# A change to a kernel

A Trainium2 kernel in raw Bass. Each change is traced through the code before it is run; then its result is given, and at the end why.

## The inputs

From the reference program:

~~~python
D_MODEL = 1024
BATCH = 1
SEQ = 1024
DEPTH = 2
BLOCK = 128
ROPE_THETA = 500000.0
ROPE_FRACTION = 4
EPS = 1e-6
CONV_CH = 512
CONV_K = 3
DIFF_HEADS = 4
DIFF_DK = 64
DIFF_DV = 128
SWA_Q_HEADS = 16
SWA_KV_HEADS = 4
SWA_HEAD_DIM = 64
SWA_WINDOW = 128
MEM_LEN = 256
XATTN_HEADS = 4
XATTN_HEAD_DIM = 128
N_GROUPS = 4
EXPERTS_PER_GROUP = 8
N_EXPERTS = N_GROUPS * EXPERTS_PER_GROUP
TOP_K = 2
EXPERT_HIDDEN = 512
A_IN = 3 * CONV_CH
DIFF_QK = DIFF_HEADS * 2 * DIFF_DK
B_IN = 2 * DIFF_QK + DIFF_HEADS * DIFF_DV
HYB_IN = A_IN + B_IN
HYB_OUT = CONV_CH + DIFF_HEADS * DIFF_DV
SWA_QW = SWA_Q_HEADS * SWA_HEAD_DIM
SWA_KVW = SWA_KV_HEADS * SWA_HEAD_DIM
SWA_IN = SWA_QW + 2 * SWA_KVW
XATTN_W = XATTN_HEADS * XATTN_HEAD_DIM
kernel_name = "hybrid_conv_diffattn_swa_sink_xmem_hmoe"
_drawn_inputs = setup_inputs
def setup_inputs(seed: int = 0) -> dict:
    key = jax.random.key(seed)
    ks = iter(jax.random.split(key, 32))
    n_even = (DEPTH + 1) // 2
    n_odd = DEPTH // 2
    f32 = jnp.float32
    def nrm(shape, scale):
        return jax.random.normal(next(ks), shape, f32) * scale
    def gain(shape):
        return 1.0 + 0.05 * jax.random.normal(next(ks), shape, f32)
    D = D_MODEL
    return {
        "x": nrm((BATCH, SEQ, D), 1.0),
        "mem": nrm((BATCH, MEM_LEN, D), 1.0),
        "mem_norm": gain((D,)),
        "mem_w_kv": nrm((D, 2 * XATTN_W), D ** -0.5),
        "norm_mix": gain((DEPTH, D)),
        "norm_xattn": gain((DEPTH, D)),
        "norm_ffn": gain((DEPTH, D)),
        "hyb_w_in": nrm((n_even, D, HYB_IN), D ** -0.5),
        "hyb_conv_w": nrm((n_even, CONV_K, CONV_CH), CONV_K ** -0.5),
        "diff_lambda": nrm((n_even, 4, DIFF_DK), 0.1),
        "diff_subln": gain((n_even, DIFF_DV)),
        "hyb_w_out": nrm((n_even, HYB_OUT, D), HYB_OUT ** -0.5),
        "swa_w_qkv": nrm((n_odd, D, SWA_IN), D ** -0.5),
        "swa_b_qkv": nrm((n_odd, SWA_IN), 0.02),
        "swa_sinks": nrm((n_odd, SWA_Q_HEADS), 0.5),
        "swa_w_out": nrm((n_odd, SWA_QW, D), SWA_QW ** -0.5),
        "swa_b_out": nrm((n_odd, D), 0.02),
        "xattn_w_q": nrm((DEPTH, D, XATTN_W), D ** -0.5),
        "xattn_w_o": nrm((DEPTH, XATTN_W, D), XATTN_W ** -0.5),
        "moe_w_group": nrm((DEPTH, D, N_GROUPS), D ** -0.5),
        "moe_b_group": nrm((DEPTH, N_GROUPS), 0.01),
        "moe_w_router": nrm((DEPTH, D, N_EXPERTS), D ** -0.5),
        "moe_b_router": nrm((DEPTH, N_EXPERTS), 0.01),
        "moe_w_gate_up": nrm((DEPTH, N_EXPERTS, D, 2 * EXPERT_HIDDEN), D ** -0.5),
        "moe_w_down": nrm((DEPTH, N_EXPERTS, EXPERT_HIDDEN, D), EXPERT_HIDDEN ** -0.5),
        "final_norm": gain((D,)),
    }
def setup_inputs(seed=0):
    import zlib
    import numpy as np
    out = dict(_drawn_inputs(seed))
    spreads = {}
    factors = {'norm_xattn': 3.13, 'swa_sinks': 5.827, 'moe_b_group': 3.819, 'moe_b_router': 3.401}
    for name, (base, spread) in spreads.items():
        noise = np.random.default_rng([zlib.crc32(name.encode()), seed]).standard_normal(out[name].shape)
        drawn = base * np.exp(spread * noise) if base else spread * noise
        out[name] = __import__('jax').numpy.asarray(drawn.astype(out[name].dtype))
    for name, factor in factors.items():
        out[name] = (out[name] * factor).astype(out[name].dtype)
    return out
~~~

## The kernel

This version passes the check below. Parts that the changes do not touch are left out, as marked.

~~~python
import math
from contextlib import ExitStack
import concourse.bass as bass
from concourse import mybir
P = 128
ALU = mybir.AluOpType
ACT = mybir.ActivationFunctionType
F32 = mybir.dt.float32
BF16 = mybir.dt.bfloat16
U32 = mybir.dt.uint32
I32 = mybir.dt.int32
AX = mybir.AxisListType.X
D = 1024
S = 1024
KD = D // P
NB = S // P
MEM = 256
MB = MEM // P
CONV_CH, DIFF_HEADS = 512, 4
SWA_KV = 4
XH = 4
NG, EPG, NE = 4, 8, 32
EH = 512
# ... lines 24 to 40 stand in the diff
            return ctx.enter_context(nc.sbuf_tensor(name, shape, dt))
        phase = []
        def sem(name, keep=False):
            s = nc.alloc_semaphore(name=name)
            if not keep:
                phase.append(s)
            return s
        credits = []
        def loop_sem(name, credit):
            s = sem(name)
            credits.append((s, credit))
            return s
        def give_credits(sp):
            for s, credit in credits:
                sp.sem_inc(s, credit)
            credits.clear()
# ... lines 57 to 61 left out
        hT = sb("hT", [P, KD, S])
        yT = sb("yT", [P, KD, S])
        W = sb("W", [P, 14336])
        prob = sb("prob", [P, 2048])
        probT = sb("probT", [P, 1024])
        qk = sb("qk", [P, 3, S])
        raw = sb("raw", [P, S])
        tmp = sb("tmp", [P, S])
        val = sb("val", [P, 1024])
        rope = sb("rope", [P, 2, S])
        memK = sb("memK", [P, XH, MEM])
        memV = sb("memV", [P, MB, XH * P])
        ident = sb("ident", [P, P])
        rot = sb("rot", [P, P])
        iota = sb("iota", [P, P])
        tok_id = sb("tok_id", [P, NB])
        ident_b = sb("ident_b", [P, P], BF16)
# ... lines 79 to 91 stand in the diff
        msq = sb("msq", [P, NB])
        rstd = sb("rstd", [P, NB])
        nmax = sb("nmax", [P, 2, 4])
        psum_ = sb("psum_", [P, 2, 4])
        rsum = sb("rsum", [P, 2, 4])
        ratio = sb("ratio", [P, 2])
        slots = raw[:, 0:NTT].bitcast(U32)
        pos_u = sb("pos_u", [P, 2, NB], U32)
        wgt = sb("wgt", [P, 2, NB])
# ... lines 101 to 107 stand in the diff
        pU = ctx.enter_context(nc.psum_tensor("pU", [P, 512], F32))
        h_dram = nc.dram_tensor("h_rows", [S, D], F32, kind="Internal").ap()
        y_dram = nc.dram_tensor("y_rows", [NT_MAX * TS, D], F32, kind="Internal").ap()
        slot = [W[:, 1024 * b:1024 * (b + 1)].rearrange("p (k n) -> p k n", k=KD) for b in range(6)]
        w_out = W[:, 6144:14336].rearrange("p (k n) -> p k n", k=KD)
        yflat = yT[:, :, :].rearrange("p k n -> p (k n)")
        s_const = sem("const_loaded", keep=True)
# ... lines 115 to 120 stand in the diff
            zero_rows = yflat[:, 4096:5120]
            lam1, lam2, lam3, lam4 = (sem(f"lambda_step{i}") for i in range(4))
            lraw = raw[:, 0:512].rearrange("p (a b) -> p a b", a=4)
            with nc.Block() as block:
                @block.sync
                def _(sp):
                    small = [
                        (ident[:], constants[:, C_ID:C_ID + P]), (rot[:], constants[:, C_R:C_R + P]),
                        (iota[:], constants[:, C_IOTA:C_IOTA + P]),
# ... lines 130 to 155 stand in the diff
                    nc.vector.tensor_copy(mask_b[:, 0, :], prob[:, 256:384])
                    nc.vector.memset(ones_b[:], 1.0)
                    nc.vector.memset(mhalf[:], -0.5)
                    nc.vector.tensor_tensor(tmp[:, 0:64], raw[:, 0:64], raw[:, 64:128], ALU.mult)
                    nc.vector.tensor_tensor(tmp[:, 64:128], raw[:, 128:192], raw[:, 192:256],
                                            ALU.mult).then_inc(lam1, 1)
                    dve.wait_ge(lam1, 1)
                    nc.vector.tensor_reduce(lamv[:, 0:2], tmp[:, 0:128].rearrange("p (a b) -> p a b", a=2),
                                            AX, ALU.add).then_inc(lam2, 1)
                    dve.wait_ge(lam3, 1)
                    nc.vector.tensor_tensor(lamv[:, 0:1], lamv[:, 3:4], lamv[:, 2:3],
                                            ALU.subtract).then_inc(lam4, 1)
                    dve.wait_ge(lam4, 1)
                    nc.vector.tensor_scalar(neg_lam[:], lamv[:, 0:1], -LAMBDA_INIT, None, ALU.add)
                    nc.vector.tensor_scalar(subln[:], subln[:], 1.0 - LAMBDA_INIT, None, ALU.mult)
# ... lines 171 to 178 stand in the diff
                def _(act):
                    act.wait_ge(zeroed, 1)
                    for t in range(NE, NT_MAX):
                        act.dma_start(y_dram[t * TS:(t + 1) * TS, :], zero_rows[0:TS, :]).then_inc(s_zero, 16)
                    act.wait_ge(lam2, 1)
                    nc.scalar.activation(lamv[:, 2:4], lamv[:, 0:2], ACT.Exp).then_inc(lam3, 1)
        def stream(name, nblk, src, gain, feed, kin=0, w_ready=None, bias=None, dst=hT, rows=False,
# ... lines 186 to 204 left out
            with nc.Block() as block:
                @block.sync
                def _(sp):
                    if final:
                        sp.dma_start(gbc, final_norm.partition_broadcast(P)).then_inc(gfin, 16)
                    if bias is not None:
                        sp.dma_start(bbc, bias.partition_broadcast(P)).then_inc(gfin, 16)
# ... lines 212 to 225 left out
                def _(pool):
# ... lines 227 to 304 left out
                def _(pe):
# ... lines 306 to 317 left out
                    for c in range(nblk):
                        if feed == "project":
                            if c >= 2:
                                pe.wait_ge(x_done, c - 1)
                            for h in range(2):
                                for k in range(kin):
                                    ins = nc.tensor.matmul((A, B)[c % 2][:, 512 * h:512 * h + 512],
                                                           yT[:, k, c * P:(c + 1) * P],
                                                           w_out[:, k, 512 * h:512 * h + 512],
                                                           start=(k == 0), stop=(k == kin - 1))
                                ins.then_inc(pr_done, 1)
                            if c and not final:
                                transposes(c - 1)
                        elif not final:
# ... lines 332 to 341 stand in the diff
                @block.tensor
                def _(pe):
                    pe.wait_ge(s_kv, 16)
                    for h in range(XH):
                        for k in range(KD):
                            ins = nc.tensor.matmul((A, B)[h // 2][:, 512 * (h % 2):512 * (h % 2) + MEM], w_out[:, k, h * P:(h + 1) * P],
# ... lines 348 to 355 left out
                def _(act):
                    for h in range(XH):
                        act.wait_ge(mm_done, h + 1)
                        nc.scalar.activation(memK[:, h, :], (A, B)[h // 2][:, 512 * (h % 2):512 * (h % 2) + MEM], ACT.Copy)
                    for m in range(MB):
                        act.wait_ge(mm_done, XH + m + 1)
                        nc.scalar.activation(memV[:, m, :], C[:, 512 * m:512 * m + 512], ACT.Copy)
        def hybrid():
# ... lines 364 to 366 left out
            w_loaded = [sem(f"hyb_w{b}_loaded") for b in range(6)]
            product = [sem(f"hyb_product{b}") for b in range(6)]
# ... lines 369 to 372 left out
            raw_done = sem("hyb_raw")
            swapped = sem("hyb_swapped")
            rope_step = sem("hyb_rope_step")
            v_copied = sem("hyb_v_copied")
            scored = sem("hyb_scores")
            maxed = sem("hyb_max")
            exped = sem("hyb_exp")
            ratio_step = sem("hyb_ratio_step")
            combined = sem("hyb_combined")
            turned0 = sem("hyb_probT_low")
            turned1 = sem("hyb_probT_high")
            copied0 = sem("hyb_probT_low_copied")
            copied1 = sem("hyb_probT_high_copied")
            weighed = sem("hyb_pv")
# ... lines 387 to 389 left out
            o_turned = sem("hyb_oT_psum")
# ... lines 391 to 396 left out
            with nc.Block() as block:
                @block.sync
                def _(sp):
                    with sp.Fori(0, 4) as j:
                        for b in range(6):
                            col = j * P + col0[b]
                            sp.wait_ge(product[b], j)
                            if col0[b] == 0:
                                sp.sem_inc(passed, 1)
                            sp.dma_start(slot[b], w_in[:, :, bass.ds(col, P)]).then_inc(w_loaded[b], 16)
                    sp.dma_start(w_out, hyb_w_out[0].rearrange("(k p) n -> p k n", p=P)).then_inc(s_wo[0], 16)
                @block.tensor
                def _(pe):
                    def project(j, b, pair):
                        pe.wait_ge(w_loaded[b], j * 16 + 16)
                        for n in range(2):
                            for k in range(KD):
                                ins = nc.tensor.matmul(pair[:, 512 * n:512 * n + 512], slot[b][:, k, :],
                                                       hT[:, k, 512 * n:512 * n + 512],
                                                       start=(k == 0), stop=(k == KD - 1))
                        ins.then_inc(product[b], 1)
                    def swap_halves():
                        for n in range(2):
                            ins = nc.tensor.matmul(C[:, 512 * n:512 * n + 512], rot[:],
                                                   raw[:, 512 * n:512 * n + 512], start=True, stop=True)
                        ins.then_inc(swapped, 1)
# ... lines 423 to 434 left out
                    def turn(j, n):
                        pe.wait_ge(combined, j * 8 + n + 1)
                        for b in range(n + 1):
                            ins = nc.tensor.transpose(C[:, b * P:(b + 1) * P], prob[:, b * P:(b + 1) * P], ident[:])
                            if b == min(n, 3):
                                ins.then_inc(turned0, 1)
                        if n > 3:
                            ins.then_inc(turned1, 1)
# ... lines 443 to 524 left out
                def _(pool):
                    with pool.Fori(0, 4) as j:
                        pool.wait_ge(sub_step, j * 4 + 3)
                        nc.gpsimd.tensor_tensor(rstd[:, :], msq[:, :], mhalf[:, :], ALU.pow).then_inc(sub_rstd, 1)
                @block.vector
                def _(dve):
                    with dve.Fori(0, 4) as j:
# ... lines 532 to 548 left out
                        for t in range(2):
                            dve.wait_ge(raw_done, j * 2 + t + 1)
                            nc.vector.tensor_tensor(qk[:, t, :], raw[:, :], rope[:, 0, :],
                                                    ALU.mult).then_inc(rope_step, 1)
                            if t == 0:
                                dve.wait_ge(o_stored, j * 2)
                            else:
                                dve.wait_ge(rope_step, j * 6 + 3)
                            dve.wait_ge(swapped, j * 2 + t + 1)
                            nc.vector.tensor_tensor(tmp[:, :], C, rope[:, 1, :], ALU.mult).then_inc(rope_step, 1)
                            dve.wait_ge(rope_step, j * 6 + 3 * t + 2)
                            nc.vector.tensor_tensor(qk[:, t, :], qk[:, t, :], tmp[:, :],
                                                    ALU.add).then_inc(rope_step, 1)
                        dve.wait_ge(rope_step, j * 6 + 6)
                        for n in range(NB):
                            w = (n + 1) * P
                            for m in range(2):
                                dve.wait_ge(scored, j * 16 + 2 * n + m + 1)
                                nc.vector.tensor_reduce(nmax[:, 0, m:m + 1], (A, B)[m][:, 0:w], AX, ALU.max,
                                                        negate=True).then_inc(maxed, 1)
                            dve.wait_ge(exped, j * 16 + 2 * n + 2)
                            dve.wait_ge(o_copied, j * 8 + n)
                            nc.vector.reciprocal(rsum[:, 0, 0:2], psum_[:, 0, 0:2]).then_inc(ratio_step, 1)
# ... lines 572 to 575 left out
                            nc.vector.scalar_tensor_tensor(prob[:, 0:w], prob[:, 1024:1024 + w], ratio[:, 0:1],
                                                           prob[:, 0:w], ALU.mult, ALU.add).then_inc(combined, 1)
                            if n > 3:
                                dve.wait_ge(turned1, j * 4 + n - 3)
                                dve.wait_ge(weighed, j * 8 + n)
                                nc.vector.tensor_copy(probT[:, 512:w], C[:, 512:w]).then_inc(copied1, 1)
                            dve.wait_ge(weighed, j * 8 + n + 1)
# ... lines 583 to 587 left out
                        nc.vector.tensor_reduce(ssum[:, :], osq, AX, ALU.add).then_inc(sub_step, 1)
                        dve.wait_ge(sub_step, j * 4 + 2)
                        nc.vector.tensor_scalar(msq[:, :], ssum[:, :], 1.0 / P, EPS, ALU.mult,
                                                ALU.add).then_inc(sub_step, 1)
# ... lines 592 to 597 stand in the diff
            product = [sem(name + f"_product{b}") for b in range(nproj)]
            raw_done = sem(name + "_raw")
            swapped = sem(name + "_swapped")
            rope_step = sem(name + "_rope_step")
            v_added = sem(name + "_v_added")
            scored = sem(name + "_scores")
            max_step = sem(name + "_max_step")
            maxed = sem(name + "_max")
            exped = sem(name + "_exp")
            sunk = sem(name + "_sink_difference")
            sunk_e = sem(name + "_sink_exp")
            recip_step = sem(name + "_recip_step")
            turned = sem(name + "_probT_psum")
            copied0 = sem(name + "_probT_low_copied")
            copied1 = sem(name + "_probT_high_copied")
            weighed = sem(name + "_pv")
            scaled = sem(name + "_o_scaled")
            o_turned = sem(name + "_oT_psum")
            o_stored = sem(name + "_oT_stored")
            s_bias = sem(name + "_v_bias_loaded")
            NS = n_steps
            ow = 64 if windowed else P
            vbias = val[:, 768:1024]
            if windowed:
                vv = val[:, 0:512].rearrange("p (n e) -> p n e", n=NB)
            osb = val[:, 512:768] if windowed else tmp[:, 0:512]
            PR = [prob[:, 0:1024].rearrange("p (r w) -> p r w", r=4),
                  prob[:, 1024:2048].rearrange("p (r w) -> p r w", r=4)]
            SC = [t.rearrange("p (r w) -> p r w", r=4) for t in (A, B)]
            def width(n):
                return P if windowed and n == 0 else 256
            with nc.Block() as block:
                @block.sync
                def _(sp):
                    if windowed:
                        sp.dma_start(vbias, swa_b_qkv[0, 1280:1536].partition_broadcast(P)).then_inc(s_bias, 16)
                    with sp.Fori(0, loops) as j:
                        for b in range(nproj):
                            sp.wait_ge(product[b], j)
# ... lines 637 to 650 left out
                    def project(j, b, pair):
                        pe.wait_ge(w_loaded[b], (j * 16 + 16) * (2 if windowed and b == 2 else 1))
                        for n in range(2):
                            for k in range(KD):
                                ins = nc.tensor.matmul(pair[:, 512 * n:512 * n + 512], slot[b][:, k, :],
                                                       hT[:, k, 512 * n:512 * n + 512],
                                                       start=(k == 0), stop=(k == KD - 1))
                        ins.then_inc(product[b], 1)
# ... lines 659 to 677 left out
                    def turn(j, n):
                        pe.wait_ge(exped, j * NS + n + 1)
                        nb = width(n) // P
                        for r in range(4):
                            for b in range(nb):
                                ins = nc.tensor.transpose(C[:, (2 * r + b) * P:(2 * r + b + 1) * P],
                                                          PR[n % 2][:, r, b * P:(b + 1) * P], ident[:])
                            if r % 2:
                                ins.then_inc(turned, 1)
# ... lines 687 to 701 left out
                    def turn_out(j, n):
                        pe.wait_ge(scaled, j * NS + n + 1)
                        pe.wait_ge(o_stored, j * NS + n)
                        for b in range(4 * ow // P):
                            ins = nc.tensor.transpose(pU[:, b * P:(b + 1) * P], osb[:, b * P:(b + 1) * P], ident[:])
                        ins.then_inc(o_turned, 1)
# ... lines 708 to 854 left out
            ld = sem(n_ + "_loaded")
# ... lines 856 to 903 left out
                def _(sp):
                    sp.dma_start(wr[:, :, 0:NG], moe_w_group[l].rearrange("(k p) n -> p k n", p=P)).then_inc(ld, 16)
                    sp.dma_start(wr[:, :, NG:NG + NE],
                                 moe_w_router[l].rearrange("(k p) n -> p k n", p=P)).then_inc(ld, 16)
                    sp.dma_start(rb[:, 0:NG], moe_b_group[l].partition_broadcast(P)).then_inc(ld, 16)
                    sp.dma_start(rb[:, NG:NG + NE], moe_b_router[l].partition_broadcast(P)).then_inc(ld, 16)
                    load_expert(sp, l, 0, 0, w_gu, w_dn, lambda: None, lambda: None)
# ... lines 911 to 932 left out
                def _(act):
                    act.wait_ge(ge1, 1)
                    nc.scalar.activation(gexp, gexp, ACT.Exp).then_inc(ge1, 1)
                    act.wait_ge(ge2, 1)
                    nc.scalar.activation(pe2, pe2, ACT.Exp).then_inc(ge2, 1)
# ... lines 938 to 1049 left out
        def experts(l, w_gu, w_dn):
# ... lines 1051 to 1072 left out
            with nc.Block() as block:
# ... lines 1074 to 1108 left out
                    def turn(i, count):
                        pe.wait_ge(gathered[i], count)
                        for h in range(2):
                            for b in range(4):
                                k = 4 * h + b
                                ins = nc.tensor.transpose(T[h][:, b * P:b * P + TS], xg[i][0:TS, k * P:(k + 1) * P],
                                                          ident[0:TS, 0:TS])
                            ins.then_inc(x_turned, 1)
# ... lines 1117 to 1142 left out
                def _(act):
                    n = rounds(act)
                    with act.Fori(1, n + 1) as r:
                        for u in range(2):
# ... lines 1147 to 1154 left out
                            nc.scalar.activation(ysb[u][0:TS, 0:512], Y[0][0:TS, :], ACT.Copy).then_inc(y0, 1)
# ... lines 1156 to 1159 left out
                    for u in range(2):
                        act.wait_ge(stored[u], n * 16 + 16)
                        act.sem_inc(passed, 1)
                @block.vector
                def _(dve):
                    def keep(done):
# ... lines 1166 to 1173 left out
                    with dve.Fori(1, rounds(dve) + 1) as r:
                        for u in range(2):
# ... lines 1176 to 1185 left out
                            nc.vector.tensor_copy(ysb[u][0:TS, 512:1024], Y[1][0:TS, :]).then_inc(y1, 1)
        def load_out_matrix(w, i):
            def go(sp):
                k = w.shape[0] // P
                sp.dma_start(w_out[:, 0:k, :], w.rearrange("(k p) n -> p k n", p=P)).then_inc(s_wo[i], 16)
# ... lines 1191 to 1201 stand in the diff
        def rows_cleared(sp):
            sp.wait_ge(s_zero, 16 * XT)
        stream("in0", NB, xs, 1, "load", preload=rows_cleared)
# ... lines 1205 to 1214 left out
        expert_w0 = [[sem(f"moe0_{w}_loaded{i}", keep=True) for i in range(2)] for w in ("gate_up", "down")]
        router(0, *expert_w0)
        end_phase()
        experts(0, *expert_w0)
# ... lines 1219 to 1226 stand in the diff
        short_attention("cross1", False, xattn_w_q[1].rearrange("(k p) n -> p k n", p=P),
                        load_out_matrix(xattn_w_o[1], 3), 2, XH)
        end_phase()
        stream("att1", NB, xs, 6, "project", kin=4, w_ready=s_wo[3], rows=True)
        end_phase()
        expert_w1 = [[sem(f"moe1_{w}_loaded{i}", keep=True) for i in range(2)] for w in ("gate_up", "down")]
# ... lines 1233 to 1242 left out
def shape_constants():
# ... lines 1244 to 1248 left out
    rope = np.zeros((P, 2, S), f)
# ... lines 1250 to 1258 left out
    c[:, C_ID:C_ID + P] = np.eye(P)
    c[:, C_R:C_R + P] = swap
    c[:, C_TRI:C_TRI + P] = r[:, None] < r[None, :]
    c[:, C_CAUSAL:C_CAUSAL + P] = np.where(r[None, :] > r[:, None], NEG, 0.0)
    c[:, C_PREV:C_PREV + P] = np.where(r[None, :] <= r[:, None], NEG, 0.0)
# ... lines 1264 to 1269 stand in the diff
    from concourse.bass_utils import run_bass_kernel_spmd as _run
    nc = _bacc.Bacc("TRN2", target_bir_lowering=False, num_devices=1)
# ... lines 1272 to 1277 stand in the diff
                                   kind="ExternalInput").ap())
    args.append(nc.dram_tensor("out_dram", (1, S, D), F32, kind="ExternalOutput").ap())
    build(nc, *args)
    r = _run(nc, [arrays], core_ids=[0])
    return r.results[0]["out_dram"]
~~~

## The check

Each version is built for the chip and then run in the instruction-level simulator with its race detector on. The run must end, and the outputs must be finite and agree with the reference within bounds. A version can fail by a data race, a semaphore race, a deadlock, NaN or inf, wrong values, a read of memory that it has not written, or a refusal by the build. The simulator fills memory that was never written with NaN and refuses most reads of bytes that still belong to an earlier tile.

## Change 1, to the kernel above

~~~diff
--- before.py
+++ after.py
@@ -24,17 +24,27 @@
 EPS = 1e-6
 NEG = -1.0e30
 LAMBDA_INIT = 0.8 - 0.6 * math.exp(-0.3 * 0)
-TS = 112
+TS = 128
 XT = 2 * S // TS
 NT_MAX = NE + XT
 NTT = NT_MAX + 2
 assert NE % 2 == 0 and XT % 2 == 0
 JT = -(-S // TS) - 1
 C_ID, C_R, C_TRI, C_CAUSAL, C_PREV, C_IOTA, C_TOK, C_ALL = 0, 128, 256, 384, 512, 640, 768, 776
+V_GAIN = 0
+V_CONV = V_GAIN + 7 * KD
+V_SUBLN = V_CONV + 3 * 4
+V_QB = V_SUBLN + 1
+V_KB = V_QB + 8
+V_LAM = V_KB + 2
+V_SINK = V_LAM + 256
+V_VB = V_SINK + 16
+V_ALL = V_VB + 256
+V_KEEP = V_LAM
 def build(nc, x, mem, mem_norm, mem_w_kv, norm_mix, norm_xattn, norm_ffn, hyb_w_in, hyb_conv_w,
           diff_lambda, diff_subln, hyb_w_out, swa_w_qkv, swa_b_qkv, swa_sinks, swa_w_out, swa_b_out,
           xattn_w_q, xattn_w_o, moe_w_group, moe_b_group, moe_w_router, moe_b_router,
-          moe_w_gate_up, moe_w_down, final_norm, rope_tables, constants, out):
+          moe_w_gate_up, moe_w_down, final_norm, rope_tables, constants, vectors, out):
     ctx = ExitStack()
     with ctx:
         def sb(name, shape, dt=F32):
@@ -79,13 +89,14 @@
         tri_b = sb("tri_b", [P, P], BF16)
         ones_b = sb("ones_b", [P, P], BF16)
         mask_b = sb("mask_b", [P, 2, P], BF16)
-        gains = sb("gains", [P, 7, KD])
-        conv_w = sb("conv_w", [P, 3, 4])
-        subln = sb("subln", [P, 1])
+        vecs = sb("vecs", [P, V_KEEP])
+        gains = vecs[:, V_GAIN:V_CONV].rearrange("p (g k) -> p g k", g=7)
+        conv_w = vecs[:, V_CONV:V_SUBLN].rearrange("p (t b) -> p t b", t=3)
+        subln = vecs[:, V_SUBLN:V_QB]
+        q_bias = vecs[:, V_QB:V_KB]
+        k_bias = vecs[:, V_KB:V_KEEP]
         neg_lam = sb("neg_lam", [P, 1])
         lamv = sb("lamv", [P, 4])
-        q_bias = sb("q_bias", [P, 8])
-        k_bias = sb("k_bias", [P, SWA_KV])
         sinks = sb("sinks", [P, 2, 16])
         mhalf = sb("mhalf", [P, NB])
         ssum = sb("ssum", [P, NB])
@@ -101,7 +112,7 @@
         tile_e = raw[:, 128:128 + NTT].bitcast(I32)
         nround = sb("nround", [P, 1], I32)
         icol = sb("icol", [P, 2], U32)
-        sinkx = sb("sinkx", [P, 2, 4])
+        sinkx = sb("sinkx", [P, 4, 4])
         pairs = [ctx.enter_context(nc.psum_tensor(f"pair{i}", [P, 1024], F32)) for i in range(3)]
         A, B, C = (t[:, :] for t in pairs)
         pO = ctx.enter_context(nc.psum_tensor("pO", [P, 512], F32))
@@ -115,6 +126,14 @@
         s_x = sem("x_loaded", keep=True)
         s_zero = sem("rows_cleared", keep=True)
         s_wo = [sem(f"out_weights_loaded{i}", keep=True) for i in range(4)]
+        s_mem = sem("memory_loaded", keep=True)
+        s_kv = sem("memory_weights_loaded", keep=True)
+        memx = yflat[:, 0:2048].rearrange("p (c n) -> p c n", c=MB)
+        memT = yflat[:, 2048:4096].rearrange("p (k n) -> p k n", k=KD)
+        def load_memory(sp):
+            for c in range(MB):
+                sp.dma_start(memx[:, c, :], mem[0, c * P:(c + 1) * P, :]).then_inc(s_mem, 16)
+            sp.dma_start(w_out, mem_w_kv.rearrange("(k p) n -> p k n", p=P)).then_inc(s_kv, 16)
         def setup():
             cast_done = sem("constants_cast")
             zeroed = sem("zero_rows_ready")
@@ -130,26 +149,19 @@
                         (tok_id[:], constants[:, C_TOK:C_TOK + NB]),
                         (prob[:, 0:384], constants[:, C_TRI:C_TRI + 384]),
                         (rope[:, :, :], rope_tables),
-                        (conv_w[:, :, :], hyb_conv_w[0].rearrange("j (b p) -> p j b", p=P)),
-                        (subln[:, :], diff_subln.rearrange("a p -> p a")),
-                        (raw[:, 0:256], diff_lambda[0].rearrange("a b -> (a b)").partition_broadcast(P)),
-                        (q_bias[:, :], swa_b_qkv[0, 0:1024].rearrange("(b p) -> p b", p=P)),
-                        (k_bias[0:64, :], swa_b_qkv[0, 1024:1280].rearrange("(b p) -> p b", p=64)),
-                        (k_bias[64:128, :], swa_b_qkv[0, 1024:1280].rearrange("(b p) -> p b", p=64)),
-                        (raw[:, 256:272], swa_sinks[0].partition_broadcast(P)),
+                        (vecs[:, :], vectors[:, 0:V_KEEP]),
+                        (raw[:, 0:272], vectors[:, V_LAM:V_VB]),
                     ]
-                    for i, g in enumerate([mem_norm, norm_mix[0], norm_xattn[0], norm_ffn[0],
-                                           norm_mix[1], norm_xattn[1], norm_ffn[1]]):
-                        small.append((gains[:, i, :], g.rearrange("(k p) -> p k", p=P)))
                     for dst, src in small:
-                        sp.dma_start(dst, src, allow_slow_non_contiguous=True).then_inc(s_const, 16)
-                    assert len(small) == 20
+                        sp.dma_start(dst, src).then_inc(s_const, 16)
+                    assert len(small) == 8
+                    load_memory(sp)
                     for c in range(NB):
                         sp.dma_start(xs[:, c, :], x[0, c * P:(c + 1) * P, :]).then_inc(s_x, 16)
                 @block.vector
                 def _(dve):
                     nc.vector.memset(zero_rows, 0.0).then_inc(zeroed, 1)
-                    dve.wait_ge(s_const, 320)
+                    dve.wait_ge(s_const, 128)
                     nc.vector.tensor_copy(ident_b[:], ident[:])
                     nc.vector.tensor_copy(tri_b[:], prob[:, 0:128])
                     nc.vector.tensor_copy(mask_b[:, 1, :], prob[:, 128:256])
@@ -171,8 +183,7 @@
                     nc.vector.tensor_scalar(q_bias[:], q_bias[:], 0.125, None, ALU.mult)
                     for row, sign in ((0, 1.0), (1, -1.0)):
                         ins = nc.vector.tensor_scalar(
-                            sinks[:, row, :].rearrange("p (g l i) -> p g l i", g=4, l=2),
-                            raw[:, 256:272].rearrange("p (g i l) -> p g l i", g=4, l=2), sign, None, ALU.mult)
+                            sinks[:, row, :], raw[:, 256:272], sign, None, ALU.mult)
                     ins.then_inc(cast_done, 1)
                     dve.wait_ge(cast_done, 1)
                 @block.scalar
@@ -332,10 +343,6 @@
                             transposes(c)
                     if feed == "project" and not final:
                         transposes(nblk - 1)
-        s_mem = sem("memory_loaded", keep=True)
-        s_kv = sem("memory_weights_loaded", keep=True)
-        memx = yflat[:, 0:2048].rearrange("p (c n) -> p c n", c=MB)
-        memT = yflat[:, 2048:4096].rearrange("p (k n) -> p k n", k=KD)
         def memory_kv():
             mm_done = sem("memkv_product")
             with nc.Block() as block:
@@ -592,6 +599,265 @@
                         dve.wait_ge(sub_rstd, j + 1)
                         nc.vector.tensor_tensor(ofull, ofull, rstd[:, :].unsqueeze(2).broadcast_to([P, NB, P]),
                                                 ALU.mult).then_inc(sub_step, 1)
+        def window_attention():
+            NBLK, NS = 6, 2 * NB
+            K_, V_ = 4, 5
+            w_loaded = [sem(f"win_w{b}_loaded") for b in range(NBLK)]
+            product = [loop_sem(f"win_product{b}", 1) for b in range(NBLK)]
+            vb_loaded = sem("win_v_bias_loaded")
+            raw_done = loop_sem("win_raw", 5)
+            swapped = loop_sem("win_swapped", 5)
+            rope_step = loop_sem("win_rope_step", 15)
+            v_added = loop_sem("win_v_added", 1)
+            scored = loop_sem("win_scores", NS)
+            max_step = loop_sem("win_max_step", NS)
+            maxed = loop_sem("win_max", NS)
+            sunk = loop_sem("win_sink_difference", NS)
+            exped = loop_sem("win_exp", NS)
+            sunk_e = loop_sem("win_sink_exp", NS)
+            summed = loop_sem("win_sum", NS)
+            inverted = loop_sem("win_reciprocal", NS)
+            turned0 = loop_sem("win_probT_psum_low", NS)
+            turned1 = loop_sem("win_probT_psum_high", NS)
+            copied0 = loop_sem("win_probT_low_copied", NS)
+            copied1 = loop_sem("win_probT_high_copied", NS)
+            weighed = loop_sem("win_pv", NS)
+            scaled = loop_sem("win_o_scaled", NS)
+            o_turned = loop_sem("win_oT_psum", NS)
+            o_stored = loop_sem("win_oT_stored", NS)
+            passed = sem("win_passed")
+            w_src = swa_w_qkv[0].rearrange("(k p) n -> p k n", p=P)
+            flat = [W[:, 1024 * b:1024 * (b + 1)] for b in range(6)]
+            Q = [qk[:, 0, :], qk[:, 1, :], qk[:, 2, :], flat[3]]
+            Kz = [flat[4], flat[5]]
+            vv = val[:, :].rearrange("p (n e) -> p n e", n=NB)
+            vbias = prob[:, 1024:1152]
+            osb = [tmp[:, 0:256], tmp[:, 256:512]]
+            PR = [prob[:, 1024 * i:1024 * (i + 1)].rearrange("p (r w) -> p r w", r=4) for i in range(2)]
+            SC = [t.rearrange("p (r w) -> p r w", r=4) for t in (A, B)]
+            cT = C.rearrange("p (r w) -> p r w", r=4)
+            pT = probT[:, :].rearrange("p (r w) -> p r w", r=4)
+            def width(s):
+                return P if s < 2 else 256
+            def at(j, s):
+                return j * NS + s + 1
+            with nc.Block() as block:
+                @block.sync
+                def _(sp):
+                    give_credits(sp)
+                    with sp.Fori(1, 3) as j:
+                        for b in range(NBLK):
+                            sp.wait_ge(product[(b + 3) % 6], j + 1 if b >= 3 else j)
+                            sp.sem_inc(passed, 1)
+                            if b == V_:
+                                sp.dma_start(slot[b % 3], w_src[:, :, bass.ds((j - 1) * P + 1280, P)]
+                                             ).then_inc(w_loaded[b], 16)
+                                sp.wait_ge(turned1, j * NS)
+                                sp.sem_inc(passed, 1)
+                                sp.dma_start(vbias, vectors[:, bass.ds((j - 1) * P + V_VB, P)]
+                                             ).then_inc(vb_loaded, 16)
+                            elif b == K_:
+                                sp.dma_start(slot[b % 3], w_src[:, :, bass.ds((j - 1) * P + 1024, P)]
+                                             ).then_inc(w_loaded[b], 16)
+                            else:
+                                for h in range(2):
+                                    sp.dma_start(slot[b % 3][:, :, 64 * h:64 * h + 64],
+                                                 w_src[:, :, bass.ds((j - 1) * 512 + 256 * h + 64 * b, 64)]
+                                                 ).then_inc(w_loaded[b], 16)
+                    load_out_matrix(swa_w_out[0], 2)(sp)
+                @block.tensor
+                def _(pe):
+                    def project(j, b):
+                        pe.wait_ge(w_loaded[b], j * (16 if b == K_ else 32))
+                        for n in range(2):
+                            for k in range(KD):
+                                ins = nc.tensor.matmul((A, B)[b % 2][:, 512 * n:512 * n + 512], slot[b % 3][:, k, :],
+                                                       hT[:, k, 512 * n:512 * n + 512],
+                                                       start=(k == 0), stop=(k == KD - 1))
+                        ins.then_inc(product[b], 1)
+                    def swap_halves(j, t):
+                        pe.wait_ge(raw_done, j * 5 + t + 1)
+                        pe.wait_ge(rope_step, j * 15 + 3 * t - 1)
+                        for n in range(2):
+                            ins = nc.tensor.matmul(C[:, 512 * n:512 * n + 512], rot[:],
+                                                   raw[:, 512 * n:512 * n + 512], start=True, stop=True)
+                        ins.then_inc(swapped, 1)
+                    def scores(j, s):
+                        n, g, w = s // 2, s % 2, width(s)
+                        pe.wait_ge(exped, at(j, s - 2))
+                        k0 = (n - 1) * P if n else 0
+                        for r in range(4):
+                            nc.tensor.matmul(SC[s % 2][:, r, 0:w], Q[r][:, n * P:(n + 1) * P],
+                                             Kz[g][:, k0:k0 + w], start=True, stop=False)
+                            ins = nc.tensor.matmul(SC[s % 2][:, r, 0:w], ident_b[:],
+                                                   mask_b[:, :, :].rearrange("p a b -> p (a b)")[:, 256 - w:256],
+                                                   start=False, stop=True)
+                        ins.then_inc(scored, 1)
+                    def turn(j, s):
+                        pe.wait_ge(exped, at(j, s))
+                        for r in range(4):
+                            if r == 0:
+                                pe.wait_ge(copied0, at(j, s - 1))
+                            if r == 2:
+                                pe.wait_ge(copied1, at(j, s - 1))
+                            for b in range(width(s) // P):
+                                ins = nc.tensor.transpose(cT[:, r, b * P:(b + 1) * P],
+                                                          PR[s % 2][:, r, b * P:(b + 1) * P], ident[:])
+                            if r % 2:
+                                ins.then_inc((turned0, turned1)[r // 2], 1)
+                    def weigh(j, s):
+                        n, g, nb = s // 2, s % 2, width(s) // P
+                        pe.wait_ge(scaled, at(j, s - 1))
+                        for r in range(4):
+                            if r % 2 == 0:
+                                pe.wait_ge((copied0, copied1)[r // 2], at(j, s))
+                            for b in range(nb):
+                                ins = nc.tensor.matmul(pO[:, r * 64:(r + 1) * 64], pT[:, r, b * P:(b + 1) * P],
+                                                       vv[:, n - nb + 1 + b, 64 * g:64 * g + 64],
+                                                       start=(b == 0), stop=(b == nb - 1))
+                        ins.then_inc(weighed, 1)
+                    def turn_out(j, s):
+                        pe.wait_ge(scaled, at(j, s))
+                        pe.wait_ge(o_stored, at(j, s - 1))
+                        for b in range(2):
+                            ins = nc.tensor.transpose(pU[:, b * P:(b + 1) * P],
+                                                      osb[s % 2][:, b * P:(b + 1) * P], ident[:])
+                        ins.then_inc(o_turned, 1)
+                    with pe.Fori(1, 3) as j:
+                        pe.wait_ge(exped, j * NS)
+                        pe.wait_ge(copied1, j * NS)
+                        pe.wait_ge(copied0, j * NS)
+                        project(j, 0)
+                        project(j, 1)
+                        for b in range(2, NBLK):
+                            swap_halves(j, b - 2)
+                            if b == V_:
+                                pe.wait_ge(w_loaded[V_], j * 16)
+                                pe.wait_ge(raw_done, j * 5 + 4)
+                                for n in range(NB):
+                                    for k in range(KD):
+                                        ins = nc.tensor.matmul(B[:, n * P:(n + 1) * P], hT[:, k, n * P:(n + 1) * P],
+                                                               slot[V_ % 3][:, k, :],
+                                                               start=(k == 0), stop=(k == KD - 1))
+                                ins.then_inc(product[V_], 1)
+                            else:
+                                project(j, b)
+                        swap_halves(j, 4)
+                        pe.wait_ge(rope_step, j * 15 + 15)
+                        pe.wait_ge(v_added, j + 1)
+                        scores(j, 0)
+                        scores(j, 1)
+                        for s in range(NS):
+                            turn(j, s)
+                            if s + 2 < NS:
+                                scores(j, s + 2)
+                            if s:
+                                turn_out(j, s - 1)
+                            weigh(j, s)
+                        turn_out(j, NS - 1)
+                @block.scalar
+                def _(act):
+                    def exps(j, s):
+                        w, i = width(s), s % 2
+                        act.wait_ge(maxed, at(j, s))
+                        act.wait_ge((turned0, turned1)[1], at(j, s - 2))
+                        act.wait_ge(inverted, at(j, s - 2))
+                        for r in range(4):
+                            ins = nc.scalar.activation(PR[i][:, r, 0:w], SC[i][:, r, 0:w], ACT.Exp,
+                                                       bias=nmax[:, i, r:r + 1], accum_out=psum_[:, i, r:r + 1])
+                        ins.then_inc(exped, 1)
+                        act.wait_ge(sunk, at(j, s))
+                        nc.scalar.activation(sinkx[:, 2 + i, :], sinkx[:, i, :], ACT.Exp).then_inc(sunk_e, 1)
+                    def store(j, s):
+                        act.wait_ge(o_turned, at(j, s))
+                        g, n = s % 2, s // 2
+                        nc.scalar.activation(yT[:, bass.ds(4 * (j - 1) + 2 * g, 2), n * P:(n + 1) * P],
+                                             pU[:, 0:256].rearrange("p (b n) -> p b n", b=2),
+                                             ACT.Copy).then_inc(o_stored, 1)
+                    with act.Fori(1, 3) as j:
+                        for t in range(5):
+                            act.wait_ge(product[t], j + 1)
+                            act.wait_ge(rope_step, j * 15 + 3 * t - 2)
+                            act.wait_ge(swapped, j * 5 + t)
+                            bias = k_bias[:, bass.ds(j - 1, 1)] if t == K_ else q_bias[:, bass.ds(4 * (j - 1) + t, 1)]
+                            nc.scalar.activation(raw[:, :], (A, B)[t % 2], ACT.Identity, bias=bias,
+                                                 scale=1.0 if t == K_ else 0.125).then_inc(raw_done, 1)
+                        act.wait_ge(v_added, j + 1)
+                        exps(j, 0)
+                        exps(j, 1)
+                        for s in range(NS):
+                            w = width(s)
+                            act.wait_ge(turned0, at(j, s))
+                            act.wait_ge(weighed, at(j, s - 1))
+                            nc.scalar.activation(pT[:, 0:2, 0:w], cT[:, 0:2, 0:w], ACT.Copy).then_inc(copied0, 1)
+                            if s:
+                                store(j, s - 1)
+                            if s + 2 < NS:
+                                exps(j, s + 2)
+                        store(j, NS - 1)
+                @block.vector
+                def _(dve):
+                    def maxima(j, s):
+                        w, i, g = width(s), s % 2, s % 2
+                        dve.wait_ge(scored, at(j, s))
+                        dve.wait_ge(exped, at(j, s - 2))
+                        nc.vector.tensor_reduce(nmax[:, i, :], SC[i][:, :, 0:w], AX, ALU.max,
+                                                negate=True).then_inc(max_step, 1)
+                        dve.wait_ge(max_step, at(j, s))
+                        nc.vector.tensor_tensor(nmax[:, i, :], nmax[:, i, :],
+                                                sinks[:, 1, bass.ds(8 * (j - 1) + 4 * g, 4)],
+                                                ALU.min).then_inc(maxed, 1)
+                        dve.wait_ge(maxed, at(j, s))
+                        dve.wait_ge(sunk_e, at(j, s - 2))
+                        nc.vector.tensor_tensor(sinkx[:, i, :], nmax[:, i, :],
+                                                sinks[:, 0, bass.ds(8 * (j - 1) + 4 * g, 4)],
+                                                ALU.add).then_inc(sunk, 1)
+                    nc.vector.memset(Kz[0][64:128, :], 0.0)
+                    nc.vector.memset(Kz[1][0:64, :], 0.0)
+                    with dve.Fori(1, 3) as j:
+                        for t in range(5):
+                            parts = [(Kz[0], 0, 64), (Kz[1], 64, 128)] if t == K_ else [(Q[t], 0, P)]
+                            dve.wait_ge(raw_done, j * 5 + t + 1)
+                            dve.wait_ge(scored, j * NS)
+                            for dst, lo, hi in parts:
+                                ins = nc.vector.tensor_tensor(dst[lo:hi, :], raw[lo:hi, :], rope[lo:hi, 0, :], ALU.mult)
+                            ins.then_inc(rope_step, 1)
+                            dve.wait_ge(swapped, j * 5 + t + 1)
+                            dve.wait_ge(rope_step, j * 15 + 3 * t)
+                            dve.wait_ge(o_turned, j * NS)
+                            nc.vector.tensor_tensor(tmp[:, :], C, rope[:, 1, :], ALU.mult).then_inc(rope_step, 1)
+                            dve.wait_ge(rope_step, j * 15 + 3 * t + 2)
+                            for dst, lo, hi in parts:
+                                ins = nc.vector.tensor_tensor(dst[lo:hi, :], dst[lo:hi, :], tmp[lo:hi, :], ALU.add)
+                            ins.then_inc(rope_step, 1)
+                        dve.wait_ge(product[V_], j + 1)
+                        dve.wait_ge(vb_loaded, j * 16)
+                        dve.wait_ge(weighed, j * NS)
+                        nc.vector.tensor_tensor(vv, B.rearrange("p (n e) -> p n e", n=NB),
+                                                vbias.unsqueeze(1).broadcast_to([P, NB, P]),
+                                                ALU.add).then_inc(v_added, 1)
+                        maxima(j, 0)
+                        maxima(j, 1)
+                        for s in range(NS):
+                            w, i = width(s), s % 2
+                            dve.wait_ge(exped, at(j, s))
+                            dve.wait_ge(sunk_e, at(j, s))
+                            nc.vector.tensor_tensor(psum_[:, i, :], psum_[:, i, :], sinkx[:, 2 + i, :],
+                                                    ALU.add).then_inc(summed, 1)
+                            dve.wait_ge(summed, at(j, s))
+                            nc.vector.reciprocal(rsum[:, i, :], psum_[:, i, :]).then_inc(inverted, 1)
+                            dve.wait_ge(turned1, at(j, s))
+                            dve.wait_ge(weighed, at(j, s - 1))
+                            nc.vector.tensor_copy(pT[:, 2:4, 0:w], cT[:, 2:4, 0:w]).then_inc(copied1, 1)
+                            if s + 2 < NS:
+                                maxima(j, s + 2)
+                            dve.wait_ge(weighed, at(j, s))
+                            dve.wait_ge(inverted, at(j, s))
+                            dve.wait_ge(o_turned, at(j, s - 2))
+                            nc.vector.tensor_tensor(osb[i].rearrange("p (r e) -> p r e", r=4),
+                                                    pO[:, 0:256].rearrange("p (r e) -> p r e", r=4),
+                                                    rsum[:, i, :].unsqueeze(2).broadcast_to([P, 4, 64]),
+                                                    ALU.mult).then_inc(scaled, 1)
         def short_attention(name, windowed, w_src, w_next, n_steps, loops):
             nproj = 4 if windowed else 1
             w_loaded = [sem(name + f"_w{b}_loaded") for b in range(nproj)]
@@ -1191,11 +1457,7 @@
             return go
         setup()
         end_phase()
-        def load_memory(sp):
-            for c in range(MB):
-                sp.dma_start(memx[:, c, :], mem[0, c * P:(c + 1) * P, :]).then_inc(s_mem, 16)
-            sp.dma_start(w_out, mem_w_kv.rearrange("(k p) n -> p k n", p=P)).then_inc(s_kv, 16)
-        stream("memory", MB, memx, 0, "load", dst=memT, preload=load_memory)
+        stream("memory", MB, memx, 0, "load", dst=memT)
         end_phase()
         memory_kv()
         end_phase()
@@ -1219,8 +1481,7 @@
         end_phase()
         stream("moe0_in", NB, xs, 4, "combine")
         end_phase()
-        short_attention("window", True, swa_w_qkv[0].rearrange("(k p) n -> p k n", p=P),
-                        load_out_matrix(swa_w_out[0], 2), NB, SWA_KV)
+        window_attention()
         end_phase()
         stream("mix1", NB, xs, 5, "project", kin=KD, w_ready=s_wo[2], bias=swa_b_out[0])
         end_phase()
@@ -1264,6 +1525,19 @@
     c[:, C_IOTA:C_IOTA + P] = r[None, :]
     c[:, C_TOK:C_TOK + NB] = r[:, None] + P * np.arange(NB)[None, :]
     return rope, c
+def small_vectors(a):
+    import numpy as np
+    by_p = [np.reshape(g, (KD, P)).T for g in (a["mem_norm"], a["norm_mix"][0], a["norm_xattn"][0],
+                                               a["norm_ffn"][0], a["norm_mix"][1], a["norm_xattn"][1],
+                                               a["norm_ffn"][1])]
+    by_p.append(np.reshape(a["hyb_conv_w"][0], (3 * 4, P)).T)
+    by_p.append(np.reshape(a["diff_subln"], (1, P)).T)
+    b = a["swa_b_qkv"][0]
+    by_p.append(np.transpose(np.reshape(b[0:1024], (2, 2, 4, 64)), (1, 3, 0, 2)).reshape(P, 8))
+    by_p.append(np.reshape(b[1024:1280], (2, P)).T)
+    rows = [np.reshape(a["diff_lambda"][0], (1, 256)), np.reshape(a["swa_sinks"][0], (1, 16)),
+            np.reshape(b[1280:1536], (1, 256))]
+    return np.ascontiguousarray(np.concatenate(by_p + [np.repeat(r, P, axis=0) for r in rows], axis=1))
 def kernel(**inputs):
     import numpy as _np
     import concourse.bacc as _bacc
@@ -1272,6 +1546,7 @@
     arrays, args = {}, []
     given = [(name, _np.ascontiguousarray(inputs[name])) for name in _INS]
     given += list(zip(("rope_tables", "constants"), shape_constants()))
+    given.append(("vectors", small_vectors(dict(given))))
     for name, a in given:
         arrays[f"in_{name}_dram"] = a
         args.append(nc.dram_tensor(f"in_{name}_dram", a.shape, mybir.dt.from_np(a.dtype),
~~~

### Trace

1. The diff, hunk by hunk.
 - Constants: `TS` 112→128 and the `V_*` offsets; `build` gains `vectors`.
 - `vecs` [P,79] replaces five small buffers; `sinkx` grows to [P,4,4].
 - `s_mem`, `s_kv`, `memx`, `memT`, `load_memory` move ahead of `setup`.
 - Setup: 20 small DMAs become 8, `s_const` wait 320→128, memory loads issued here, sinks in natural order.
 - New `window_attention`: W, qk, val, prob, probT, tmp, raw, all PSUM pairs, pO, pU, about 34 semaphores.
 - The "memory" stream loses its preload; the call is swapped.
 - Host: `small_vectors` and one more input.

2. `TS = 128`. XT = 16, NT_MAX = 48, NTT = 50, JT = 7. Can tiles run out? At most 2048/128 + 32 = 48. Both asserts hold (32 and 16 are even). `raw[:, 0:50]` and `raw[:, 128:178]` are disjoint. The clearing loop covers t = 32..47, 16 DMAs, and `s_zero` is awaited at 16*16 = 256. The transpose output `T[h][:, b*P:b*P+TS]` ends at 512, one bank, and `xg[i][0:128]` is a full tile. Most of the router and the expert matmuls is left out; no printed line breaks.

3. Offsets. V_CONV 56, V_SUBLN 68, V_QB 69, V_KB 77, V_LAM 79, V_SINK 335, V_VB 351, V_ALL 607. Host columns: 56+12+1+8+2 = 79, then 256+16+256 gives 607. `raw[:, 0:272]` takes 79..351, so lambda sits at 0..255 and sinks at 256..271, as the DVE reads them. conv_w as (12,128).T gives column 4t+b, matching `(t b)`. The bytes of vecs come before `s_const` 128 = 8*16; the list is ident, rot, iota, tok_id, prob, rope, vecs, raw, which is eight. The old 320 was 20*16. Space: vecs is 316 B against 324 B before, and sinkx adds 32 B.

4. `load_memory` in setup. Does it overlap anything? memx is yflat 0:2048, zero_rows 4096:5120, w_out is W 6144:14336; printed setup lines use none of the first or third. `s_mem` and `s_kv` are kept semaphores, so the loads may cross the phase end. `pe.wait_ge(s_kv, 16)` is unchanged. The stream's wait on s_mem is left out; the amount of increments is the same.

5. Head layout. Q slot b loads columns (j-1)*512+256h+64b, which is head 8(j-1)+4h+b in partitions 64h..64h+63. The q bias transpose (h,e | j,r) gives column 4(j-1)+r, matching `q_bias[:, bass.ds(4 * (j - 1) + t, 1)]`. K columns 1024+128(j-1) hold KV heads 2(j-1) and 2(j-1)+1, and k_bias column j-1 agrees. Query head 8(j-1)+4g+r belongs to KV head 2(j-1)+g, which is Kz[g]. The other half of Kz is zeroed by two memsets, and Kz writes inside the loop touch only `lo:hi`. Sinks index 8(j-1)+4g. Output chunk 4(j-1)+2g+b is (8(j-1)+4g)*64/128+b. All consistent.

6. Weight slots. For b = 0, j = 1: product[3] ≥ 1, the credit. For b = 3: product[0] ≥ 2, the reader of slot 0. For j = 2, b = 0: product[3] ≥ 2. Q waits `j*32` for two DMAs, K and V wait `j*16` for one; always the full sum. Slots use W 0:3072, Q[3] and Kz 3072:6144, w_out starts at 6144. Disjoint.

7. Projection on PSUM. b=0→A, 1→B, 2→A after swap_halves(0) saw raw_done +1 (A read), 3→B after +2, 4→A after +3, V→B after `j*5+4` (t=3 read B). C: swap t waits rope_step 15j+3t-1, which is step 2 of t-1. For j = 2, t = 0 that is 29, reached by t = 4 of j = 1. raw: ACT waits 15j+3t-2 (first multiply) and swapped 5j+t. tmp: 15j+3t covers the preceding add, and `o_turned` j*16 covers the last osb reads. Read-after-write adds on DVE wait 15j+3t+2. V groups are sequential in each bank, so by the Trainium skill's "PSUM" page a later start clears bits, not finished data.

8. vbias lies in prob 1024:1152, inside PR[1]. Can the j=2 load overwrite live probabilities? `sp.wait_ge(turned1, j * NS)` needs 32, the last transposes of s=15. Can the exponentials overwrite vbias early? ACT waits `v_added` j+1 before exps(0). Closed both ways. vv is rewritten only after weighed j*16.

9. Step s. A/B: scores(s+2) waits exped(s), and maxima(s) precedes exps(s) through maxed. C: ACT reads r=0,1 (first bank), DVE r=2,3 (second bank); PE waits copied0 before r=0 and copied1 before r=2. Could ACT and DVE collide in one bank? Each r is 256 floats, so two fill exactly 2 KiB; no. pT writes wait weighed(s-1). PR writes wait turned1(s-2). psum_ and sinkx[2+i] are covered by inverted(s-2); sinkx[i] by sunk_e(s-2); nmax[i] by exped(s-2), and DVE's own reads of it before that by sunk_e(s-2). osb[i] waits o_turned(s-2); pO waits scaled(s-1); pU waits o_stored(s-1). Same-engine reads on DVE wait max_step, maxed, summed, inverted.

10. Values. s=0,1 have width 128 and mask row 1 (causal, from prob 128:256); s≥2 take prev and current with K from (n-1)*128. vv index is 0 for n=0 and n-1+b later. nmax = min(-max, -sink) and sinkx = sink - max, exponentiated into rows 2,3 and added to the sum. The softmax with sink is right. At s=15, n=7: K columns 768:1024, vv 6 and 7.

11. Is there a cycle? PE in s: turn(s), scores(s+2), turn_out(s-1), weigh(s). turn_out(s-1) needs scaled(s-1), for which DVE needs scored(s+1) and weighed(s-1), both from PE's iteration s-1. ACT: copy(s) needs weighed(s-1); store(s-1) needs turn_out(s-1), ahead of weigh(s); exps(s+2) needs maxed(s+2) from scores(s+2), and DVE reaches it after copied1(s), which needs only turned1(s). weigh(s) needs copied0/1(s). At s=15 the exps and scores are skipped, turn_out(15) and store(15) close the pass. No cycle.

12. Credits. Could an engine increment reach a semaphore before its credit? PE first waits exped, copied1, copied0 ≥ 16, issued after the credits of product, swapped, scored and turned. weighed follows a wait on scaled, and o_turned follows one on o_stored; both are credited later than their partner. o_stored is incremented after o_turned 17, after PE saw o_stored 16. ACT's raw_done follows PE's product. DVE's rope_step follows ACT's wait on it; v_added follows weighed ≥ 16. All ordered.

13. Legality. GpSimd gains no work, DVE takes one PSUM input per instruction, all PSUM writes are fp32 by PE. The two-SBUF-input operations start in equal quadrants (`lo:hi` on each), which meets the "VectorE: DVE Perf Modes" page. Each matmul output stays within a bank.

14. Weighing. No fault appears in the printed lines. The riskiest new access is the j=2 vbias DMA into PR[1], closed by `sp.wait_ge(turned1, j * NS)` and by ACT's `v_added` wait. What remains is the left-out expert code at TS = 128. The forecast is a pass.

Verdict before the run: it passes the check (chance of passing: 86 in 100).

### Result

The version passed the check.

## Why change 1 passed

A near version failed with a data race:

~~~text
PsumBankConflict: PSUM bank conflict (core 0): PE WRITE(pO) and the earlier DVE READ(pO) both use PSUM bank 6, partitions 0-31, and nothing orders them: the earlier instruction is DVE instruction #858 and engine PE is only synchronized with DVE instructions through #857.
Prior Instruction I-5444 : DVE TensorTensor wait:S[win_oT_psum]>=R[DVE_tmp_5378] out=[dt.float32@tmp_set:[[1024, 128], [1, 256]]] in=[dt.float32@pO_set:[[512, 128], [1, 256]], dt.float32@rsum_set:[[8, 128], [1, 4], [0, 64]]] op=AluOpType.mult  update:S[win_o_scaled]++1
[cut]
~~~

From that version to this one (the hunks that bear on the fault; one other is left out):

~~~diff
--- before.py
+++ after.py
@@ -638,6 +638,4 @@
             cT = C.rearrange("p (r w) -> p r w", r=4)
             pT = probT[:, :].rearrange("p (r w) -> p r w", r=4)
-            O = [pO[:, 256 * i:256 * (i + 1)] for i in range(2)]
-            OT = [pU[:, 256 * i:256 * (i + 1)] for i in range(2)]
             def width(s):
                 return P if s < 2 else 256
@@ -710,10 +708,10 @@
                     def weigh(j, s):
                         n, g, nb = s // 2, s % 2, width(s) // P
-                        pe.wait_ge(scaled, at(j, s - 2))
+                        pe.wait_ge(scaled, at(j, s - 1))
                         for r in range(4):
                             if r % 2 == 0:
                                 pe.wait_ge((copied0, copied1)[r // 2], at(j, s))
                             for b in range(nb):
-                                ins = nc.tensor.matmul(O[s % 2][:, r * 64:(r + 1) * 64], pT[:, r, b * P:(b + 1) * P],
+                                ins = nc.tensor.matmul(pO[:, r * 64:(r + 1) * 64], pT[:, r, b * P:(b + 1) * P],
                                                        vv[:, n - nb + 1 + b, 64 * g:64 * g + 64],
                                                        start=(b == 0), stop=(b == nb - 1))
@@ -721,7 +719,7 @@
                     def turn_out(j, s):
                         pe.wait_ge(scaled, at(j, s))
-                        pe.wait_ge(o_stored, at(j, s - 2))
+                        pe.wait_ge(o_stored, at(j, s - 1))
                         for b in range(2):
-                            ins = nc.tensor.transpose(OT[s % 2][:, b * P:(b + 1) * P],
+                            ins = nc.tensor.transpose(pU[:, b * P:(b + 1) * P],
                                                       osb[s % 2][:, b * P:(b + 1) * P], ident[:])
                         ins.then_inc(o_turned, 1)
@@ -754,7 +752,7 @@
                             if s + 2 < NS:
                                 scores(j, s + 2)
-                            weigh(j, s)
                             if s:
                                 turn_out(j, s - 1)
+                            weigh(j, s)
                         turn_out(j, NS - 1)
                 @block.scalar
@@ -775,5 +773,5 @@
                         g, n = s % 2, s // 2
                         nc.scalar.activation(yT[:, bass.ds(4 * (j - 1) + 2 * g, 2), n * P:(n + 1) * P],
-                                             OT[s % 2].rearrange("p (b n) -> p b n", b=2),
+                                             pU[:, 0:256].rearrange("p (b n) -> p b n", b=2),
                                              ACT.Copy).then_inc(o_stored, 1)
                     with act.Fori(1, 3) as j:
@@ -860,5 +856,5 @@
                             dve.wait_ge(o_turned, at(j, s - 2))
                             nc.vector.tensor_tensor(osb[i].rearrange("p (r e) -> p r e", r=4),
-                                                    O[i].rearrange("p (r e) -> p r e", r=4),
+                                                    pO[:, 0:256].rearrange("p (r e) -> p r e", r=4),
                                                     rsum[:, i, :].unsqueeze(2).broadcast_to([P, 4, 64]),
                                                     ALU.mult).then_inc(scaled, 1)
~~~

The easiest place to break was pO. DVE scales step s-1 out of it while PE is ready to write step s. In this version `pe.wait_ge(scaled, at(j, s - 1))` stands before the first matmul of `weigh(j, s)`, so the last DVE read of pO is finished.

The near version split pO into halves, `O[s % 2]`, and waited only for `scaled, at(j, s - 2)`. The two 256-column fp32 halves have disjoint bytes, but pO is 512 fp32 columns, one 2 KiB bank. Its message says so: PE WRITE(pO) against DVE READ(pO), bank 6, with PE synchronized only through DVE instruction #857 while the read is #858, the multiply that increments `win_o_scaled`. The other waits ahead of r = 0 did not help: `copied0` comes from ACT, and both it and `exped(s)` depend only on DVE work that stands before that multiply. `copied1` is awaited only at r = 2.

The rule is in the Trainium skill's PSUM page and in the message: guard by bank and quadrant, not by address. pU had the same pattern, halves with `o_stored, at(j, s - 2)`; here it waits for `at(j, s - 1)`. That pU would have collided is likely, not run. With `turn_out(j, s - 1)` now before `weigh(j, s)`, PE also waits for `scaled` of s-1 there.

On a chip. No chip run of this version is shown, and a pass in the simulator leaves that open.

The trace in hindsight. Step 9 decided it: "pO waits scaled(s-1); pU waits o_stored(s-1)" names exactly the two waits that the near version had weaker. It gives them as buffer reuse and does not work through why one bank needs them, though it does apply the bank test to C. Step 14 named the vbias DMA as the riskiest access; its ordering does hold through `turned1` and `v_added`. One clause of step 11 is false: `copied1(s)` does not need only `turned1(s)`, since DVE also waits for `exped`, `sunk_e` and `summed` of s and for `weighed, at(j, s - 1)` before that copy. None of these waits needs `weigh(s)`, so the step's finding of no cycle stands. Steps 2, 4 and 14 left the router, the expert code at TS = 128 and the memory stream's wait open because those lines are left out; the pass settles them for the simulator only.

To carry over. When a PSUM tile is split or reused between PE and a reading engine, check that the writer waits for the last read of the whole bank and quadrant, since disjoint halves of one 2 KiB bank still conflict.
